# A change to a kernel

A Trainium2 kernel in Tile. Each change is traced through the code before it is run; then its result is given, and at the end why.

## The inputs

From the reference program:

~~~python
D_MODEL = 1024
BATCH = 1
SEQ = 256
DEPTH = 1
D_SSM = 512
SSM_GROUP = 16
N_SSM_GROUPS = D_SSM // SSM_GROUP
SSM_STATE = 64
N_ATT_HEADS = 8
ATT_HEAD_DIM = 64
D_ATT = N_ATT_HEADS * ATT_HEAD_DIM
D_MIX = D_SSM + D_ATT
D_IN_PROJ = D_SSM + 3 * D_ATT
MOBA_BLOCK = 256
MOBA_TOPK = 3
Q_CHUNK = 32
PEER_HEADS = 8
PEER_KEY_DIM = 256
PEER_HALF = PEER_KEY_DIM // 2
PEER_N_KEYS = 128
PEER_N_EXPERTS = PEER_N_KEYS * PEER_N_KEYS
PEER_TOPK = 16
TOKEN_CHUNK = 128
LN_EPS = 1e-5
DN_ALPHA = (2.0 * DEPTH) ** 0.25
DN_BETA = (8.0 * DEPTH) ** -0.25
NEG = -1e30
kernel_name = "hymba_s5_moba_peer_deepnorm"
~~~

The reference program's inputs, by name, type and shape:

~~~text
x: float32 [1, 256, 1024]
w_in: float32 [1, 1024, 2048]
ssm_a_re: float32 [1, 32, 64]
ssm_a_im: float32 [1, 32, 64]
ssm_log_dt: float32 [1, 32]
ssm_b_re: float32 [1, 32, 64, 16]
ssm_b_im: float32 [1, 32, 64, 16]
ssm_c_re: float32 [1, 32, 16, 64]
ssm_c_im: float32 [1, 32, 16, 64]
ssm_d: float32 [1, 32, 16]
ssm_w_glu: float32 [1, 512, 512]
w_out: float32 [1, 1024, 1024]
ln1_g: float32 [1, 1024]
ln1_b: float32 [1, 1024]
peer_w_q: float32 [1, 1024, 2048]
peer_sub_keys: float32 [1, 8, 2, 128, 128]
peer_u: float32 [1, 16384, 1024]
peer_v: float32 [1, 16384, 1024]
ln2_g: float32 [1, 1024]
ln2_b: float32 [1, 1024]
~~~

## The kernel

This version passes the check below. Parts that the changes do not touch are left out, as marked.

~~~python
import math
from contextlib import ExitStack
from itertools import chain
import concourse.bass as bass
import concourse.tile as tile
from concourse import mybir
F32 = mybir.dt.float32
F32R = mybir.dt.float32r
BF = mybir.dt.bfloat16
F16 = mybir.dt.float16
I32 = mybir.dt.int32
U32 = mybir.dt.uint32
AF = mybir.ActivationFunctionType
OP = mybir.AluOpType
AX = mybir.AxisListType
PSUM = bass.MemoryType.PSUM
D = 1024
T = 256
ND = D // 128
NPAIR = 16
NCH = 64
NK = 128
NHEAD = 8
TOPK = 16
LN_EPS = 1e-5
ALPHA = 2.0 ** 0.25
LOG2E = 1.0 / math.log(2.0)
LN2_HI = 0.693359375
LN2_LO = math.log(2.0) - LN2_HI
SC = (0.5 ** (1.0 / 3.0) * 3.0 / 8.0) ** 0.2
GSC = 2.0 ** 14
MAGIC = 1.5 * 2.0 ** 23
PI2_1 = 6.28125
PI2_2 = math.floor((2.0 * math.pi - PI2_1) * 2.0 ** 20) / 2.0 ** 20
PI2_3 = 2.0 * math.pi - PI2_1 - PI2_2
NEGBIG = -1e30
def f32(ap):
    return ap.bitcast(F32)
CFG = dict(order='mask prm zero u par b q min e1 k e0 rt c0 c kin rot s0 v a0 s1 a0 o0 a1 a1 a1 a1 a0 a0 a1 a0 o1 glu',
           u='VVVP',
           q='PPPV',
           k='VPVV',
           v='PPPV',
           glu='VV',
           wo='VPPPVVVV',
           post='VV',
           yt='AAAAVVVVVVVPVVVV',
           sst=0,
           late=[7],
           cp='PP')
def layer(ctx, tc, I, out, tap=None, upto=None):
    nc = tc.nc
    V, S, P, PE = nc.vector, nc.scalar, nc.gpsimd, nc.tensor
    const = ctx.enter_context(tc.tile_pool(name="const", bufs=1))
    stream = ctx.enter_context(tc.tile_pool(name="stream", bufs=1))
    RAWB, HIB, LOB = 4, 3, 3
    def load(src):
        raw = stream.tile([128, 1024], F32, tag="raw", bufs=RAWB, name="raw")
        nc.sync.dma_start(raw, src.rearrange("p a b -> p (a b)") if len(src.shape) == 3 else src)
        return raw
    def split(raw, eng=V, hi=None, lo=None):
        if hi is None:
            hi = stream.tile([128, 1024], F32R, tag="hi", bufs=HIB, name="hi")
            lo = stream.tile([128, 1024], F32R, tag="lo", bufs=LOB, name="lo")
        S.copy(hi, raw)
        eng.tensor_tensor(lo, raw, f32(hi), op=OP.subtract)
        return hi, lo
    ident = const.tile([128, 128], F32, name="ident")
    iotal = const.tile([128, TOPK, TOPK], BF, name="iotal")
    i1T = const.tile([128, T], F16, name="i1T")
    i2T = const.tile([128, T], F16, name="i2T")
    gT = const.tile([128, 2, T], F16, name="gT")
    GT = 8
    iotaq = const.tile([128, 128, 2], F16, name="iotaq")
    dram = ctx.enter_context(tc.tile_pool(name="dram", bufs=1, space=bass.MemoryType.DRAM))
    res_d = dram.tile([2, 128, D], F32, name="res_d")
    with tc.tile_pool(name="ip", bufs=1) as ip:
        di = ip.tile([128, 128], I32, name="di")
        P.iota(di, pattern=[[1, 128]], base=0, channel_multiplier=-1)
        V.tensor_scalar(ident, di, 0.0, None, op0=OP.is_equal)
        P.iota(iotaq, pattern=[[1, 128], [0, 2]], base=0, channel_multiplier=0,
               allow_small_or_imprecise_dtypes=True)
        P.iota(iotal, pattern=[[1, TOPK], [0, TOPK]], base=0, channel_multiplier=0,
               allow_small_or_imprecise_dtypes=True)
    ps = ctx.enter_context(tc.tile_pool(name="ps", bufs=1, space=PSUM))
    def pbank(shape):
        return ps.tile(shape, F32, tag="w", bufs=4, name="pw")
    def sbank(shape):
        return ps.tile(shape, F32, tag="s", bufs=2, name="psb")
    def abank(shape):
        return ps.tile(shape, F32, tag="a", bufs=2, name="pa")
    with ExitStack() as px:
        keep = px.enter_context(tc.tile_pool(name="keep", bufs=1))
        mixh = keep.tile([128, 8, T], F32R, name="mixh")
        mixl = keep.tile([128, 8, T], F32R, name="mixl")
        def wload(src, eng=V):
            return split(load(src), eng)
        with ExitStack() as mx:
            sb = mx.enter_context(tc.tile_pool(name="sb", bufs=1))
            def eng(g, i):
                return P if CFG[g][i] == "P" else V
            prm = sb.tile([128, 1088], F32, name="prm")
            xTh = const.tile([128, ND, T], F32R, tag="xh", name="xTh")
            xTl = const.tile([128, ND, T], F32R, tag="xl", name="xTl")
            def w_in(blk, q):
                return I["w_in"][blk, :, 2 * q:2 * q + 2, :]
            def halves_of(raw, src):
                src = src.rearrange("p a b -> p (a b)")
                for h in range(2):
                    c = slice(512 * h, 512 * h + 512)
                    yield nc.sync.dma_start(raw[:, c], src[:, c])
            raws = [stream.tile([128, 1024], F32, tag="raw", bufs=RAWB, name="raw") for _ in range(2)]
            for _ in zip(halves_of(raws[0], I["xT"][:, 0:4, :]), halves_of(raws[1], w_in(0, 0))):
                pass
            x2 = load(I["xT"][:, 4:8, :])
            w0 = [stream.tile([128, 1024], F32R, tag=t, bufs=n, name=t)
                  for t, n in (("hi", HIB), ("lo", LOB))]
            xv = [x.rearrange("p a t -> p (a t)") for x in (xTh, xTl)]
            for h in range(2):
                c = slice(512 * h, 512 * h + 512)
                split(raws[0][:, c], V, xv[0][:, c], xv[1][:, c])
                split(raws[1][:, c], eng("u", 0), w0[0][:, c], w0[1][:, c])
            split(x2, V, xv[0][:, 1024:], xv[1][:, 1024:])
            ahead = {(0, 0): w0}
            U = sb.tile([128, NPAIR, 2, 32], F32, name="U")
            Uv = U.rearrange("p a b c -> p a (b c)")
            qk = sb.tile([128, 2, 4, T], F32, name="qk")
            def tokproj(blk, pt, eng):
                for q in range(4):
                    hi, lo = ahead.get((blk, q)) or wload(w_in(blk, q), eng[q])
                    for x, w in ((xTh, hi), (xTl, hi), (xTh, lo)):
                        for k in range(2):
                            for b in range(2):
                                d = 2 * q + k
                                PE.matmul(pt[b], x[:, d, 128 * b:128 * b + 128],
                                          w[:, 512 * k:512 * k + 512],
                                          start=d == 0 and x is xTh and w is hi,
                                          stop=d == 7 and w is lo)
            def chproj(blk, scale, eng):
                pt = [pbank([128, 2, T])[:, 0] for _ in range(4)]
                for q in range(4):
                    hi, lo = wload(w_in(blk, q), eng[q])
                    for x, w in ((xTh, hi), (xTl, hi), (xTh, lo)):
                        for k in range(2):
                            d = 2 * q + k
                            for m in range(4):
                                c = slice(512 * k + 128 * m, 512 * k + 128 * m + 128)
                                PE.matmul(pt[m], w[:, c], x[:, d],
                                          start=d == 0 and x is xTh and w is hi,
                                          stop=d == 7 and w is lo)
                for m in range(4):
                    S.activation(qk[:, blk - 1, m], pt[m], AF.Copy, scale=scale)
            pw = sb.tile([128, 40, NPAIR], F32, name="pw")
            pi = sb.tile([128, NPAIR], I32, name="pi")
            Lam = sb.tile([128, 2, NPAIR, 4], F32, name="Lam")
            LamB = sb.tile([128, 2, NPAIR, 3], F32, name="LamB")
            nreg = [0]
            def reg():
                nreg[0] += 1
                return pw[:, nreg[0] - 1]
            def tt(a, b, op, o=None):
                o = reg() if o is None else o
                V.tensor_tensor(o, a, b, op=op)
                return o
            def mul(a, b, o=None):
                return tt(a, b, OP.mult, o)
            def ts(a, s1, op0, s2=None, op1=None, o=None):
                o = reg() if o is None else o
                if op1 is None:
                    V.tensor_scalar(o, a, s1, None, op0=op0)
                else:
                    V.tensor_scalar(o, a, s1, s2, op0=op0, op1=op1)
                return o
            def stt(a, s, b, op0, op1, o=None):
                o = reg() if o is None else o
                V.scalar_tensor_tensor(o, a, s, b, op0=op0, op1=op1)
                return o
            t0, t1, t2 = reg(), reg(), reg()
            def exp_(x):
                x = ts(x, -87.0, OP.max, 88.0, OP.min, o=t0)
                k = ts(x, LOG2E, OP.mult, MAGIC, OP.add, o=t1)
                k = ts(k, MAGIC, OP.subtract, o=t1)
# ... lines 183 to 189 left out
                V.tensor_copy(pi, e)
                return stt(a, 1.0, f32(pi), OP.add, OP.mult)
            def sincos(th):
                n = ts(th, 1.0 / (2.0 * math.pi), OP.mult, MAGIC, OP.add, o=t1)
# ... lines 194 to 211 left out
                co = ts(co, -2.0, OP.mult, 1.0, OP.add, o=co)
                return si, co
            def cmul(ar, ai, br, bi, dst=(None, None)):
                rr = mul(ar, br, o=dst[0])
                ii = mul(ai, bi, o=t0)
                rr = tt(rr, ii, OP.subtract, o=rr)
                ri = mul(ar, bi, o=dst[1])
                ir = mul(ai, br, o=t0)
                ri = tt(ri, ir, OP.add, o=ri)
                return rr, ri
            def lam(k):
                return Lam[:, 0, :, k - 1], Lam[:, 1, :, k - 1]
            def s5_params():
                are, aim, ldt = (prm[:, 16 * n:16 * n + 16] for n in range(3))
                dt = exp_(ldt)
                rho = exp_(mul(are, dt))
# ... lines 228 to 250 left out
                w2 = cmul(co, si, co, si)
                w4 = cmul(*w2, *w2, dst=(rot[:, 0, :, 0], rot[:, 1, :, 0]))
                return (fr, fi), r4
            Bbd = sb.tile([128, 2, NPAIR, 4, 32], F32, name="Bbd")
            Cbd = sb.tile([128, 2, NPAIR, 5, 32], F32, name="Cbd")
            MinT = sb.tile([128, 2, NPAIR, 128], F32, name="MinT")
            Kin = sb.tile([128, NPAIR, 128], F32, name="Kin")
            big = [sb.tile([128, 1024], F32, name=f"big{n}") for n in range(4)]
            rot = sb.tile([128, 2, NPAIR, NCH], F32, name="rot")
            def bc(x, n):
                return x[:, :, None].to_broadcast([128, NPAIR, n])
            def powers(L, n, xr, xi, dst, k0, sg, EE, tmp):
                v = [b[:, :256 * n].rearrange("p (a k h) -> p a k h", k=n, h=16) for b in tmp]
                sh = [128, NPAIR, n, 16]
                lr, li = (L[:, i, :, :, None].to_broadcast(sh) for i in range(2))
                if sg < 0:
                    nl = sb.tile([128, NPAIR, n], F32, name="nl")
# ... lines 268 to 270 left out
                for i, (a, b) in enumerate(((xr, xi), (xi, xr))):
                    E = EE[i]
                    p, q = (v[(2 * i + k) % len(v)] for k in range(2))
                    E.tensor_tensor(p, a, nlr if i and sg < 0 else lr, op=OP.mult)
                    E.tensor_tensor(q, b, li, op=OP.mult)
                    for g in range(2):
                        sl = slice(64 * g, 64 * g + 64)
                        o = dst[sl, i, :, k0:k0 + n, 16 * g:16 * g + 16]
                        E.tensor_tensor(o, p[sl], q[sl],
                                        op=OP.add if i and sg > 0 else OP.subtract)
            bre, bim, cre, cim = (prm[:, 48 + 256 * n:304 + 256 * n].rearrange("p (a h) -> p a h", h=16)
                                  for n in range(4))
            halves = [slice(64 * g, 64 * g + 64) for g in range(2)]
            def s5_b(f):
                Bc = sb.tile([128, 2, NPAIR, 16], F32, tag="Bc", name="Bc")
# ... lines 286 to 296 left out
            def s5_min():
                for ri in range(2):
                    for a in range(4):
                        pt = sbank([128, 4, 128])
                        for i in range(4):
                            PE.transpose(pt[:, i], Bbd[:, ri, 4 * a + i].rearrange("p j g -> p (j g)"),
                                         ident)
                        if a % 2:
                            V.tensor_copy(MinT[:, ri, 4 * a:4 * a + 4], pt)
                        else:
                            S.copy(MinT[:, ri, 4 * a:4 * a + 4], pt)
            def s5_c0():
                for i in range(2):
                    for g, sl in enumerate(halves):
                        S.activation(Cbd[sl, i, :, 0, 16 * g:16 * g + 16], (cre, cim)[i][sl],
                                     AF.Copy, scale=-1.0 if i else 1.0)
            def s5_c():
                tmp = [sb.tile([128, 1024], F32, tag=t, name="cp") for t in ("yT", "dU")]
                powers(Lam, 4, cre, cim, Cbd, 1, -1.0, (eng("cp", 0), eng("cp", 1)), tmp)
            def s5_rot():
                n = 1
                while n < NCH:
                    wr, wi = rot[:, 0, :, n - 1:n], rot[:, 1, :, n - 1:n]
                    a = [b[:, :NPAIR * n].rearrange("p (a h) -> p a h", h=n) for b in big]
                    w = [x.to_broadcast([128, NPAIR, n]) for x in (wr, wi)]
                    src = [rot[:, i, :, 0:n] for i in range(2)]
                    V.tensor_tensor(a[0], src[0], w[0], op=OP.mult)
                    V.tensor_tensor(a[1], src[1], w[1], op=OP.mult)
                    V.tensor_tensor(rot[:, 0, :, n:2 * n], a[0], a[1], op=OP.subtract)
                    V.tensor_tensor(a[2], src[0], w[1], op=OP.mult)
                    V.tensor_tensor(a[3], src[1], w[0], op=OP.mult)
                    V.tensor_tensor(rot[:, 1, :, n:2 * n], a[2], a[3], op=OP.add)
                    n *= 2
            Rt = sb.tile([128, NPAIR, NCH], F32, name="Rt")
            def s5_rt(r4):
                S.copy(Rt[:, :, 1:], bc(r4, NCH - 1))
            def s5_kin():
                Dd = sb.tile([128, 2, T], F32, tag="prob", bufs=2, name="Dd")
                Dd = Dd[0:32].rearrange("p a b -> p (a b)").rearrange("p (a g) -> p a g", g=32)
                V.tensor_tensor(Dd, ident[0:32, None, 0:32].to_broadcast([32, NPAIR, 32]),
                                prm[0:32, 1072:1088, None].to_broadcast([32, NPAIR, 32]), op=OP.mult)
                for a in range(4):
                    pt = pbank([128, 4, 128])
                    for i in range(4):
                        m = 4 * a + i
                        for ri in range(2):
                            PE.matmul(pt[0:32, i], Bbd[:, ri, m, 3],
                                      Cbd[:, ri, m, 0:4].rearrange("p j g -> p (j g)"),
                                      start=ri == 0, stop=ri == 1)
# ... lines 346 to 354 left out
            def s5_e(h):
                e = [(sbank, abank)[h]([128, 8, NCH]) for _ in range(2)]
                for ri in range(2):
                    for a in range(8):
                        PE.matmul(e[ri][:, a], MinT[:, ri, 8 * h + a], Uv[:, 8 * h + a],
                                  start=True, stop=True)
                return e
            def s5_scan(h, e, Sst):
                er, ei = e
                sl = slice(8 * h, 8 * h + 8)
                c_, s_ = rot[:, 0, sl], rot[:, 1, sl]
                V.tensor_tensor(b4[0][:, sl], er, c_, op=OP.mult)
                V.tensor_tensor(b4[1][:, sl], ei, s_, op=OP.mult)
# ... lines 368 to 370 left out
                V.tensor_tensor(b4[2][:, sl], b4[2][:, sl], b4[3][:, sl], op=OP.subtract)
                fl = slice(512 * h, 512 * h + 512)
                for d in (1, 3):
                    V.tensor_tensor_scan(big[d][:, fl], Rt.rearrange("p a c -> p (a c)")[:, fl],
                                         big[d - 1][:, fl], 0.0, op0=OP.mult, op1=OP.add)
                zr, zi = b4[1][:, sl], b4[3][:, sl]
                E = CFG["post"][h]
# ... lines 378 to 380 left out
                E = P if E == "P" else V
                x = b4[0][:, sl] if E is V else zx[:, 0, sl]
                y = b4[2][:, sl] if E is V else zx[:, 1, sl]
                E.tensor_tensor(x, zr, s_, op=OP.mult)
                E.tensor_tensor(y, zi, c_, op=OP.mult)
                E.tensor_tensor(Sst[:, 1, sl, 1:], x, y, op=OP.add)
            def s5_out(h, Sst, yT):
                pt = sbank([128, 8, NCH])
                for i in range(8):
                    a = 8 * h + i
                    PE.matmul(pt[:, i], Kin[:, a], Uv[:, a], start=True, stop=False)
                    for ri in range(2):
                        PE.matmul(pt[:, i], Cbd[:, ri, a, 1:5].rearrange("p j g -> p (j g)"),
                                  Sst[:, ri, a, 0:NCH], start=False, stop=ri == 1)
                yb = big[0][:, 512 * h:512 * h + 512]
                Y = big[0].rearrange("p (k q b c) -> p k q b c", q=4, b=2, c=32)
                S.activation(yb, pt.rearrange("p a c -> p (a c)"), AF.Gelu_apprx_tanh)
                for j in range(4):
                    for q in range(4):
                        o, i = (yT[32 * q:32 * q + 32, 2 * h:2 * h + 2, :, j, :],
                                Y[32 * j:32 * j + 32, 2 * h:2 * h + 2, q])
                        e = CFG["yt"][4 * j + q]
                        S.copy(o, i) if e == "A" else (P if e == "P" else V).tensor_copy(o, i)
            def glu(yT):
                yv = yT.rearrange("p k b j c -> p k (b j c)")
                yh = sb.tile([128, 4, T], F32R, tag="big2", name="yh")
                yl = sb.tile([128, 4, T], F32R, tag="big3", name="yl")
                for h in range(2):
                    sl = slice(2 * h, 2 * h + 2)
                    S.copy(yh[:, sl], yv[:, sl])
                    V.tensor_sub(yl[:, sl], yv[:, sl], f32(yh[:, sl]))
                W = [wload(I["w_glu"][:, 2 * i:2 * i + 2, :], eng("glu", i)) for i in range(2)]
                for m in range(4):
                    pt = sbank([128, 2, T])[:, 0]
                    for k in range(4):
                        hi, lo = W[k // 2]
                        c = slice(512 * (k % 2) + 128 * m, 512 * (k % 2) + 128 * m + 128)
                        PE.matmul(pt, hi[:, c], yh[:, k], start=k == 0, stop=False)
                        PE.matmul(pt, hi[:, c], yl[:, k], start=False, stop=False)
                        PE.matmul(pt, lo[:, c], yh[:, k], start=False, stop=k == 3)
                    sg = big[1][:, 256 * m:256 * m + 256]
                    S.activation(sg, pt, AF.Tanh, scale=0.5)
                    V.scalar_tensor_tensor(sg, sg, 1.0, yv[:, m], op0=OP.add, op1=OP.mult)
                    S.activation(mixh[:, m], sg, AF.Copy, scale=0.5)
                    V.scalar_tensor_tensor(mixl[:, m], sg, 0.5, f32(mixh[:, m]), op0=OP.mult,
                                           op1=OP.subtract)
            mb = sb.tile([128, 128], BF, name="mb")
            identb = sb.tile([128, 128], BF, name="identb")
            def masks():
                pq = sb.tile([128, 1], F32, name="pq")
                kp = sb.tile([128, 4, 32], F32, name="kp")
                P.iota(kp, pattern=[[1, 4], [4, 32]], base=0, channel_multiplier=0,
                       allow_small_or_imprecise_dtypes=True)
                for j in range(4):
                    P.iota(pq[32 * j:32 * j + 32], pattern=[[0, 1]], base=j, channel_multiplier=4,
                           allow_small_or_imprecise_dtypes=True)
                V.tensor_scalar(mb, kp.rearrange("p j c -> p (j c)"), pq, NEGBIG,
                                op0=OP.is_gt, op1=OP.mult)
                V.tensor_copy(identb, ident)
            rs = sb.tile([128, 2, 8], F32, name="rs")
            def attend(b, vn):
                nk = b + 1
                w = 128 * nk
                po = pbank([128, 8, 64])
                for n in range(4):
                    heads = [4 * (n // 2) + n % 2 + 2 * i for i in range(2)]
                    r = slice(64 * (n % 2), 64 * (n % 2) + 64)
                    pt = pbank([128, 2, T])
                    for i, h in enumerate(heads):
                        for kb in range(nk):
                            o = pt[:, i, 128 * kb:128 * kb + 128]
                            PE.matmul(o, qk[r, 0, h // 2, 128 * b:128 * b + 128],
                                      qk[r, 1, h // 2, 128 * kb:128 * kb + 128],
                                      start=True, stop=kb != b)
                            if kb == b:
                                PE.matmul(o, identb, mb, start=False, stop=True)
                    mx_ = sb.tile([128, 2], F32, tag="mx", bufs=2, name="mx_")
                    V.tensor_reduce(mx_, pt[:, :, :w], axis=AX.X, op=OP.max, negate=True)
                    p = sb.tile([128, 2, T], F32, tag="prob", bufs=2, name="p")
                    for i, h in enumerate(heads):
                        S.activation(p[:, i, :w], pt[:, i, :w], AF.Exp, bias=mx_[:, i:i + 1],
                                     accum_out=rs[:, b, h:h + 1])
                    pp = abank([128, 2, T])
                    for i in range(2):
                        for kb in range(nk):
                            PE.transpose(pp[:, i, 128 * kb:128 * kb + 128],
                                         p[:, i, 128 * kb:128 * kb + 128], ident)
                    pT = sb.tile([128, 2, T], F32, tag="pT", bufs=2, name="pT")
                    S.copy(pT[:, :, :w], pp[:, :, :w])
                    for i, h in enumerate(heads):
                        for kb in range(nk):
                            PE.matmul(po[:, h], pT[:, i, 128 * kb:128 * kb + 128],
                                      vn[:, kb, 64 * h:64 * h + 64],
                                      start=kb == 0, stop=kb == nk - 1)
                    yield
                ri = sb.tile([128, 8], F32, tag="ri", bufs=2, name="ri")
                V.reciprocal(ri, rs[:, b])
                att = sb.tile([128, 512], F32, tag="Bc", bufs=1, name="att")
                V.tensor_tensor(att.rearrange("p (h d) -> p h d", d=64), po,
                                ri[:, :, None].to_broadcast([128, 8, 64]), op=OP.mult)
                pt = pbank([128, 4, 128])
                for k in range(4):
                    PE.transpose(pt[:, k], att[:, 128 * k:128 * k + 128], ident)
                tk = slice(128 * b, 128 * b + 128)
                S.copy(mixh[:, 4:, tk], pt)
                V.tensor_sub(mixl[:, 4:, tk], pt, f32(mixh[:, 4:, tk]))
            M = {}
            zx = sb.tile([128, 2, NPAIR, NCH], F32, tag="zx", name="zx") if "P" in CFG["post"] else None
            def do(w):
                if w == "prm":
                    nc.sync.dma_start(prm, I["prm"])
                elif w == "zero":
                    V.memset(Bbd, 0.0)
                    P.memset(Cbd, 0.0)
                    P.memset(Kin, 0.0)
                    P.memset(Rt[:, :, 0:1], 0.0)
                elif w == "u":
                    pu = [pbank([128, 512]) for _ in range(2)]
                    tokproj(0, pu, [eng("u", q) for q in range(4)])
                    for b in range(2):
                        V.transpose(U[:, :, b, :], pu[b].rearrange("p (a g) -> p a g", g=32))
                elif w == "q":
                    chproj(1, 0.125, [eng("q", q) for q in range(4)])
                elif w == "k":
                    chproj(2, 1.0, [eng("k", q) for q in range(4)])
                elif w == "v":
                    pv = [pbank([128, 512]) for _ in range(2)]
                    tokproj(3, pv, [eng("v", q) for q in range(4)])
                    M["v"] = vn = sb.tile([128, 2, 512], F32, tag="dU", name="vn")
                    for b in range(2):
                        S.copy(vn[:, b], pv[b])
                elif w == "par":
                    M["p"] = s5_params()
                elif w == "b":
                    s5_b(M["p"][0])
                elif w == "c0":
                    s5_c0()
                elif w == "c":
                    s5_c()
                elif w == "rt":
                    s5_rt(M["p"][1])
                elif w == "rot":
                    s5_rot()
                elif w == "min":
                    s5_min()
                elif w == "kin":
                    s5_kin()
                elif w in ("e0", "e1"):
                    M[w] = s5_e(int(w[1]))
                elif w in ("s0", "s1"):
                    if "S" not in M:
                        M["S"] = sb.tile([128, 2, NPAIR, NCH + 1], F32, tag="Sst" if CFG["sst"] else "Bbd", name="Sst")
                        P.memset(M["S"][:, :, :, 0:1], 0.0)
                    s5_scan(int(w[1]), M["e" + w[1]], M["S"])
                elif w in ("o0", "o1"):
                    if "y" not in M:
                        M["y"] = sb.tile([128, 4, 2, 4, 32], F32, tag="yT", name="yT")
                    s5_out(int(w[1]), M["S"], M["y"])
                elif w == "mask":
                    masks()
                elif w in ("a0", "a1"):
                    if w not in M:
                        M[w] = attend(int(w[1]), M["v"])
                    next(M[w], None)
                elif w == "glu":
                    glu(M["y"])
                else:
                    raise ValueError(w)
            for w in CFG["order"].split():
                do(w)
            if tap:
                tap("U", U); tap("yT", M["y"]); tap("qk", qk); tap("Sst", M["S"]); tap("mixh", f32(mixh))
            po = [[pbank([128, 512]) for _ in range(2)] for _ in range(2)]
            LATE = CFG["late"]
            W3 = sb.tile([128, 4, 1024], F32R, tag="MinT", name="W3")
            def out_mm(b, k, w, cs=(0, 1)):
                tk = slice(128 * b, 128 * b + 128)
                hi, lo = w
                for j, (x, y) in enumerate(((mixh, hi), (mixl, hi), (mixh, lo))):
                    for c in cs:
                        PE.matmul(po[b][c], x[:, k, tk], y[:, 512 * c:512 * c + 512],
                                  start=k == 4 and j == 0, stop=k == 3 and j == 2)
            W = {}
            for k in (4, 5, 6, 7):
                if k in LATE:
                    r = W3[:, 2 * (k - 6):2 * (k - 6) + 2]
                    W[k] = split(load(I["w_out"][:, k, :]), eng("wo", k), r[:, 0], r[:, 1])
                else:
                    W[k] = wload(I["w_out"][:, k, :], eng("wo", k))
                for b in range(1 if k in LATE else 2):
                    out_mm(b, k, W[k])
            for k in range(2):
                W[k] = wload(I["w_out"][:, k, :], eng("wo", k))
            W2 = sb.tile([128, 4, 1024], F32R, tag="Bbd", name="W2")
            for k in range(2):
                W[2 + k] = split(load(I["w_out"][:, 2 + k, :]), eng("wo", 2 + k), W2[:, 2 * k], W2[:, 2 * k + 1])
            gz = sb.tile([128, 4, D], F32, tag="Cbd", name="gz")
            g1 = gz[:, 0:2]
            for i, n in enumerate(("ln1_g", "ln1_b")):
                nc.sync.dma_start(g1[:, i], I[n].to_broadcast([128, D]))
            h1b = sb.tile([128, 2, D], F32, tag="rot", name="h1b")
            xh = const.tile([128, ND, T], F32R, tag="xh", name="xh")
            xl = const.tile([128, ND, T], F32R, tag="xl", name="xl")
            st = {}
            def ln_stats(b):
                xn = load(I["xn"][b])
                z = gz[:, 2 + b]
                for c in range(2):
                    V.scalar_tensor_tensor(z[:, 512 * c:512 * c + 512], xn[:, 512 * c:512 * c + 512],
                                           ALPHA, po[b][c], op0=OP.mult, op1=OP.add)
                st[b] = norm_stats(nc, sb, z)
            def ln_apply(b):
                mean, nstd = st[b]
                z, h1 = gz[:, 2 + b], h1b[:, b]
                for c in range(2):
                    cs = slice(512 * c, 512 * c + 512)
                    S.activation(h1[:, cs], z[:, cs], AF.Identity, bias=mean, scale=-1.0)
                    P.tensor_tensor(h1[:, cs], h1[:, cs], g1[:, 0, cs], op=OP.mult)
                for c in range(2):
                    cs = slice(512 * c, 512 * c + 512)
                    V.scalar_tensor_tensor(h1[:, cs], h1[:, cs], nstd, g1[:, 1, cs], op0=OP.mult,
                                           op1=OP.add)
                    pt = st[b, c] = sbank([128, 4, 128])
                    for i in range(4):
                        k = 4 * c + i
                        PE.transpose(pt[:, i], h1[:, 128 * k:128 * k + 128], ident)
                    S.copy(xh[:, 4 * c:4 * c + 4, 128 * b:128 * b + 128], pt)
                nc.sync.dma_start(res_d[b], h1)
                if tap:
                    tap(f"h1_{b}", h1)
            def ln_low(b):
                for c in range(2):
                    o = slice(4 * c, 4 * c + 4), slice(128 * b, 128 * b + 128)
                    V.tensor_sub(xl[:, o[0], o[1]], st[b, c], f32(xh[:, o[0], o[1]]))
            for k in range(4):
                out_mm(0, k, W[k])
# ... lines 617 to 625 left out
    if upto == 'mixer':
        return
    actp = ctx.enter_context(tc.tile_pool(name="actp", bufs=1))
    HALF = NK // 2
    act = [None, None]
    act[0] = actp.tile([128, HALF, T], F32, tag="a0", name="act0")
    with ExitStack() as rx:
        sb = rx.enter_context(tc.tile_pool(name="rt", bufs=1))
        sco = sb.tile([128, 2, 16, NK], F32, name="sco")
        tops = [sb.tile([128, 16, TOPK], F32, tag="tops", bufs=2, name="tops") for _ in range(2)]
        topi = [sb.tile([128, 16, TOPK], U32, tag="topi", bufs=2, name="topi") for _ in range(2)]
        def top16(vals, idx, src, n, tag):
            tmp = sb.tile([128, n], F32, tag=tag, bufs=2, name="tmp")
            V.max(vals[:, 0:8], src)
            V.max_index(idx[:, 0:8], vals[:, 0:8], src)
            V.match_replace(tmp, vals[:, 0:8], src, -3.0e38)
            V.max(vals[:, 8:16], tmp)
            V.max_index(idx[:, 8:16], vals[:, 8:16], tmp)
        EARLY = 16
        PACE = lambda i: 1
        keys = sb.tile([128, 16, NK], F32, name="keys")
        nc.sync.dma_start(keys, I["keys"])
        def scores(hc, qT):
            for b in range(2):
                pss = pbank([128, NK])
                PE.matmul(pss, qT[:, 128 * b:128 * b + 128], keys[:, hc], start=True, stop=True)
                S.copy(sco[:, b, hc], pss)
                if hc < EARLY:
                    top16(tops[b][:, hc], topi[b][:, hc], sco[:, b, hc], NK, "t1")
        late = None
        for hc in range(16):
            hi, lo = split(load(I["w_q"][hc]), P if hc in (0, 1, 2) or hc % 4 == 3 else V)
            pt = abank([128, 2, T])[:, 0]
            dense(PE, pt, hi, lo, xh, xl, xl if hc == 0 else lo)
            qT = sb.tile([128, T], F32, tag="qT", bufs=2, name="qT")
            S.copy(qT, pt)
# ... lines 662 to 667 left out
        def u_pair(i):
            pt = sbank([128, 2, T])
            for r in range(2):
                hi, lo = split(load(I["u"][i + r]), P if r else V)
                dense(PE, pt[:, r], hi, lo, xh, xl)
            S.activation(act[0][:, i:i + 2], pt, AF.Gelu_apprx_tanh)
        gn = sb.tile([128, 2, 128], F32, name="gn")
        i1n = sb.tile([128, 2, 128], F32, name="i1n")
        i2n = sb.tile([128, 2, 128], F32, name="i2n")
        def route(b):
            for hc in range(EARLY, 16):
                yield top16(tops[b][:, hc], topi[b][:, hc], sco[:, b, hc], NK, "t1")
            topf = sb.tile([128, 16, TOPK], BF, tag="topf", bufs=1, name="topf")
            V.tensor_copy(topf, topi[b])
            cand = sb.tile([128, 8, 16, 16], F32, tag="c0", bufs=1, name="cand")
            tv = tops[b].rearrange("p (h c) k -> p h c k", c=2)
            fv = topf.rearrange("p (h c) k -> p h c k", c=2)
            sh = [128, 8, 16, 16]
            yield V.tensor_tensor(cand, tv[:, :, 0, :, None].to_broadcast(sh),
                                  tv[:, :, 1, None, :].to_broadcast(sh), op=OP.add)
            best = sb.tile([128, 8, 16], F32, tag="best", bufs=1, name="best")
            pos = sb.tile([128, 8, 16], U32, tag="pos", bufs=1, name="pos")
            for h in range(8):
                yield top16(best[:, h], pos[:, h], cand[:, h].rearrange("p a b -> p (a b)"), 256, "t2")
            ab = sb.tile([128, 2, 8, 16], U32, tag="ab", bufs=1, name="ab")
            abf = sb.tile([128, 2, 8, 16], BF, tag="abf", bufs=1, name="abf")
            V.tensor_scalar(ab[:, 0], pos, 4, None, op0=OP.logical_shift_right)
            V.tensor_scalar(ab[:, 1], pos, 15, None, op0=OP.bitwise_and)
            yield V.tensor_copy(abf, ab)
            for c, dst in ((0, i1n), (1, i2n)):
                eq = sb.tile(sh, BF, tag="c1", bufs=1, name="eq")
                yield V.tensor_tensor(eq, abf[:, c, :, None, :].to_broadcast(sh),
                                      iotal[:, None].to_broadcast(sh), op=OP.is_equal)
                yield V.tensor_tensor(eq, eq, fv[:, :, c, :, None].to_broadcast(sh), op=OP.mult)
# ... lines 702 to 705 left out
            df = sb.tile([128, 8, 16], F32, tag="df", bufs=1, name="df")
# ... lines 707 to 709 left out
            sm = sb.tile([128, 8], F32, tag="sm", bufs=1, name="sm")
# ... lines 711 to 720 left out
            gr = sb.tile([128, 128], F32, tag="gr", bufs=1, name="gr")
# ... lines 722 to 731 left out
        for _ in routing:
            pass
    actp1 = ctx.enter_context(tc.tile_pool(name="actp1", bufs=1))
    act[1] = actp1.tile([128, HALF, T], F32, tag="a1", name="act1")
    with tc.tile_pool(name="gk", bufs=1) as gk:
        def gates(t0, done):
            t = slice(t0, t0 + GT)
            sh = [128, GT // 2, 128, 2]
            o1 = gk.tile(sh, F16, tag="o1", bufs=2, name="o1")
            eq = gk.tile(sh, F16, tag="eq", bufs=1, name="eq")
            o2 = gk.tile([128, 2] + sh[1:], F16, tag="o2", bufs=2, name="o2")
            io = iotaq[:, None].to_broadcast(sh)
            def over(x):
                return x.rearrange("p (a b) -> p a b", b=2)[:, :, None, :].to_broadcast(sh)
# ... lines 746 to 765 left out
        def spread(n, total, done):
            return min(total, -(-total * (n + 1) // done))
        made = 0
        for n in range(HALF // 2):
# ... lines 770 to 783 left out
            raw = gk.tile([128, 2, T], F32, tag="ga", bufs=2, name="ga")
            S.activation(raw[:, :, :m1], pt[:, :, :m1], AF.Gelu_apprx_tanh)
            P.tensor_tensor(a[:, :, :m1], a[:, :, :m1], raw[:, :, :m1], op=OP.mult)
    wk = ctx.enter_context(tc.tile_pool(name="wk", bufs=1))
    acc = [[pbank([128, 512]) for _ in range(2)] for _ in range(2)]
    def v_split(half, i, own=None):
        hi, lo, wh, wl = own or (None, None) + tuple(
            wk.tile([128, T], F32R, tag=t, bufs=2, name=t) for t in ("wh", "wl"))
        hi, lo = split(load(I["v"][half * HALF + i]), V, hi, lo)
        S.copy(wh, act[half][:, i])
        V.tensor_sub(wl, act[half][:, i], f32(wh))
        return hi, lo, wh, wl
    def v_mm(b, t, first, last, cs=(0, 1)):
        hi, lo, wh, wl = t
        tk = slice(128 * b, 128 * b + 128)
        for j, (x, w) in enumerate(((wh, hi), (wl, hi), (wh, lo))):
            for c in cs:
                PE.matmul(acc[b][c], x[:, tk], w[:, 512 * c:512 * c + 512],
                          start=first and j == 0, stop=last and j == 2)
    def v_tile(half, i):
        t = v_split(half, i)
        for b in range(2):
            v_mm(b, t, half == 0 and i == 0, False)
    for i in range(HALF):
        v_tile(0, i)
    tail = actp.tile([128, HALF, T], F32, tag="a0", name="tail")
# ... lines 810 to 813 left out
    LAST = 4
    for i in range(HALF - LAST):
        v_tile(1, i)
    xs = [const.tile([128, 2, 1024], F32R, tag=t, name="vx") for t in ("xh", "xl")]
    last = [v_split(1, HALF - LAST + i, None if i < 2 else
                    (xs[0][:, i - 2], xs[1][:, i - 2]) + tuple(
                        wk.tile([128, T], F32R, tag=t, bufs=2, name="wx") for t in ("wx", "wy")))
            for i in range(LAST)]
    st = {}
    def ln_stats(b):
        z = tl[:, 4 + 2 * b]
        for c in range(2):
            V.scalar_tensor_tensor(z[:, 512 * c:512 * c + 512], tl[:, 2 + b, 512 * c:512 * c + 512],
                                   ALPHA, acc[b][c], op0=OP.mult, op1=OP.add)
        st[b] = norm_stats(nc, wk, z)
# ... lines 829 to 832 left out
        for e, lo, hi in parts:
# ... lines 834 to 836 left out
        for e, lo, hi in parts:
# ... lines 838 to 852 left out
    ln_apply(1)
def dense(PE, pt, hi, lo, xh, xl, last=None, beside=None):
    order = [(hi, xh), (hi, xl), (lo, xh)]
    if last is xl:
        order = [(hi, xh), (lo, xh), (hi, xl)]
    for n, (w, x) in enumerate(order):
        for d in range(ND):
            PE.matmul(pt, w[:, 128 * d:128 * d + 128], x[:, d], start=n == 0 and d == 0,
                      stop=n == 2 and d == ND - 1)
            if beside is not None and d % 4 == 3:
                next(beside, None)
def norm_stats(nc, pool, z):
    V = nc.vector
    st = pool.tile([128, 2, 6], F32, tag="st", bufs=2, name="st")
    for c in range(2):
        V.bn_stats(st[:, c], z[:, 512 * c:512 * c + 512])
    mv = pool.tile([128, 2], F32, tag="mv", bufs=2, name="mv")
    V.bn_aggr(mv, st)
    w = pool.tile([128, 6], F32, tag="nw", bufs=2, name="w")
    wi = pool.tile([128, 1], I32, tag="nwi", bufs=2, name="wi")
# ... lines 873 to 876 left out
    V.tensor_scalar(a, y0, y0, v, op0=OP.mult, op1=OP.mult)
    V.scalar_tensor_tensor(a, a, -10.0 / 3.0 * SC ** 2, a, op0=OP.add, op1=OP.mult)
    V.scalar_tensor_tensor(y, a, 5.0 * SC ** 4, y0, op0=OP.add, op1=OP.mult)
    V.tensor_scalar(a, y, y, v, op0=OP.mult, op1=OP.mult)
    V.scalar_tensor_tensor(r, a, -3.0 * (8.0 / 3.0 * SC ** 5) ** 2, y, op0=OP.add, op1=OP.mult)
    return mv[:, 0:1], r
def layout(inp):
    import numpy as np
    A = {k: np.asarray(v) for k, v in inp.items()}
# ... lines 886 to 897 left out
    def gp(a):
        return a.reshape(NPAIR, 128).T
# ... lines 900 to 911 left out
def kernel(**inputs):
# ... lines 913 to 917 left out
    args = {k: nc.dram_tensor("in_" + k, a.shape, mybir.dt.from_np(a.dtype), kind="ExternalInput").ap()
            for k, a in arrays.items()}
    out = nc.dram_tensor("out_0", (2, 128, D), F32, kind="ExternalOutput").ap()
# ... lines 921 to 928 left out
~~~

## The check

Each version is built for the chip and then run in the instruction-level simulator with its race detector on. The run must end, and the outputs must be finite and agree with the reference within bounds. A version can fail by a data race, a semaphore race, a deadlock, NaN or inf, wrong values, a read of memory that it has not written, or a refusal by the build. The simulator fills memory that was never written with NaN and refuses most reads of bytes that still belong to an earlier tile. Tile gives a tile its slot at its first write; tiles of one tag take their slots in the order in which the code first writes them, while other ready work may be reordered; a deadlock over slots is found when the kernel is built. The race detector takes semaphore waits and drains, with what follows from them, as order. Queue order serves between TensorE's matmuls and transposes, except in the row-tile case below; on another engine it does not order a compute instruction's write after an earlier compute instruction's read, whatever the distance. It also counts as data races, when nothing orders them, two engines on one PSUM bank and 32-partition quadrant, reads included; two matmuls from different row tiles of one tiling mode into one bank and quadrant; and two Pool instructions in which different Q7 cores both read or both write the same 16 partitions, the cores being counted from each operand's start partition. A wait on an engine's compute instruction covers its earlier compute instructions. Most reads of SBUF or PSUM bytes last written under another tensor's name are refused, padding included.

## Change 1, to the kernel above

~~~diff
--- before.py
+++ after.py
@@ -36,18 +36,14 @@
 NEGBIG = -1e30
 def f32(ap):
     return ap.bitcast(F32)
-CFG = dict(order='mask prm zero u par b q min e1 k e0 rt c0 c kin rot s0 v a0 s1 a0 o0 a1 a1 a1 a1 a0 a0 a1 a0 o1 glu',
-           u='VVVP',
-           q='PPPV',
-           k='VPVV',
-           v='PPPV',
+CFG = dict(order='zero mask u par b min q rt rot e0 v e1 k c0 s0 c kin s1 a0 a0 a0 a0 o0 a1 a1 a1 a1 o1 glu',
            glu='VV',
            wo='VPPPVVVV',
            post='VV',
            yt='AAAAVVVVVVVPVVVV',
            sst=0,
            late=[7],
-           cp='PP')
+           cp='VV')
 def layer(ctx, tc, I, out, tap=None, upto=None):
     nc = tc.nc
     V, S, P, PE = nc.vector, nc.scalar, nc.gpsimd, nc.tensor
@@ -100,54 +96,45 @@
             def eng(g, i):
                 return P if CFG[g][i] == "P" else V
             prm = sb.tile([128, 1088], F32, name="prm")
-            xTh = const.tile([128, ND, T], F32R, tag="xh", name="xTh")
-            xTl = const.tile([128, ND, T], F32R, tag="xl", name="xTl")
+            xT = const.tile([128, ND, T], F32, tag="xh", name="xT")
+            nc.sync.dma_start(prm[:, 0:48], I["prm"][:, 0:48])
+            for q in range(4):
+                nc.sync.dma_start(xT[:, 2 * q:2 * q + 2], I["xT"][:, 2 * q:2 * q + 2, :])
+                if q == 0:
+                    w0 = stream.tile([128, 1024], F32, tag="raw", bufs=RAWB, name="raw")
+                    for k in range(2):
+                        nc.sync.dma_start(w0[:, 512 * k:512 * k + 512], I["w_in"][0, :, k, :])
+            nc.sync.dma_start(prm[:, 48:], I["prm"][:, 48:])
+            ahead = {(0, 0): w0}
+            spot = [0]
             def w_in(blk, q):
-                return I["w_in"][blk, :, 2 * q:2 * q + 2, :]
-            def halves_of(raw, src):
-                src = src.rearrange("p a b -> p (a b)")
-                for h in range(2):
-                    c = slice(512 * h, 512 * h + 512)
-                    yield nc.sync.dma_start(raw[:, c], src[:, c])
-            raws = [stream.tile([128, 1024], F32, tag="raw", bufs=RAWB, name="raw") for _ in range(2)]
-            for _ in zip(halves_of(raws[0], I["xT"][:, 0:4, :]), halves_of(raws[1], w_in(0, 0))):
-                pass
-            x2 = load(I["xT"][:, 4:8, :])
-            w0 = [stream.tile([128, 1024], F32R, tag=t, bufs=n, name=t)
-                  for t, n in (("hi", HIB), ("lo", LOB))]
-            xv = [x.rearrange("p a t -> p (a t)") for x in (xTh, xTl)]
-            for h in range(2):
-                c = slice(512 * h, 512 * h + 512)
-                split(raws[0][:, c], V, xv[0][:, c], xv[1][:, c])
-                split(raws[1][:, c], eng("u", 0), w0[0][:, c], w0[1][:, c])
-            split(x2, V, xv[0][:, 1024:], xv[1][:, 1024:])
-            ahead = {(0, 0): w0}
+                if (blk, q) in ahead:
+                    return ahead[blk, q]
+                t, n = (("raw", RAWB), ("hi", HIB), ("lo", LOB))[spot[0] % 3]
+                spot[0] += 1
+                w = stream.tile([128, 1024], F32, tag=t, bufs=n, name="w")
+                nc.sync.dma_start(w, I["w_in"][blk, :, 2 * q:2 * q + 2, :].rearrange("p a b -> p (a b)"))
+                return w
             U = sb.tile([128, NPAIR, 2, 32], F32, name="U")
             Uv = U.rearrange("p a b c -> p a (b c)")
             qk = sb.tile([128, 2, 4, T], F32, name="qk")
-            def tokproj(blk, pt, eng):
+            def tokproj(blk, pt):
                 for q in range(4):
-                    hi, lo = ahead.get((blk, q)) or wload(w_in(blk, q), eng[q])
-                    for x, w in ((xTh, hi), (xTl, hi), (xTh, lo)):
-                        for k in range(2):
-                            for b in range(2):
-                                d = 2 * q + k
-                                PE.matmul(pt[b], x[:, d, 128 * b:128 * b + 128],
-                                          w[:, 512 * k:512 * k + 512],
-                                          start=d == 0 and x is xTh and w is hi,
-                                          stop=d == 7 and w is lo)
-            def chproj(blk, scale, eng):
+                    w = w_in(blk, q)
+                    for k in range(2):
+                        d = 2 * q + k
+                        for b in range(2):
+                            PE.matmul(pt[b], xT[:, d, 128 * b:128 * b + 128],
+                                      w[:, 512 * k:512 * k + 512], start=d == 0, stop=d == 7)
+            def chproj(blk, scale):
                 pt = [pbank([128, 2, T])[:, 0] for _ in range(4)]
                 for q in range(4):
-                    hi, lo = wload(w_in(blk, q), eng[q])
-                    for x, w in ((xTh, hi), (xTl, hi), (xTh, lo)):
-                        for k in range(2):
-                            d = 2 * q + k
-                            for m in range(4):
-                                c = slice(512 * k + 128 * m, 512 * k + 128 * m + 128)
-                                PE.matmul(pt[m], w[:, c], x[:, d],
-                                          start=d == 0 and x is xTh and w is hi,
-                                          stop=d == 7 and w is lo)
+                    w = w_in(blk, q)
+                    for k in range(2):
+                        d = 2 * q + k
+                        for m in range(4):
+                            c = slice(512 * k + 128 * m, 512 * k + 128 * m + 128)
+                            PE.matmul(pt[m], w[:, c], xT[:, d], start=d == 0, stop=d == 7)
                 for m in range(4):
                     S.activation(qk[:, blk - 1, m], pt[m], AF.Copy, scale=scale)
             pw = sb.tile([128, 40, NPAIR], F32, name="pw")
@@ -487,25 +474,23 @@
             M = {}
             zx = sb.tile([128, 2, NPAIR, NCH], F32, tag="zx", name="zx") if "P" in CFG["post"] else None
             def do(w):
-                if w == "prm":
-                    nc.sync.dma_start(prm, I["prm"])
-                elif w == "zero":
+                if w == "zero":
                     V.memset(Bbd, 0.0)
                     P.memset(Cbd, 0.0)
                     P.memset(Kin, 0.0)
                     P.memset(Rt[:, :, 0:1], 0.0)
                 elif w == "u":
-                    pu = [pbank([128, 512]) for _ in range(2)]
-                    tokproj(0, pu, [eng("u", q) for q in range(4)])
+                    pu = [abank([128, 512]) for _ in range(2)]
+                    tokproj(0, pu)
                     for b in range(2):
                         V.transpose(U[:, :, b, :], pu[b].rearrange("p (a g) -> p a g", g=32))
                 elif w == "q":
-                    chproj(1, 0.125, [eng("q", q) for q in range(4)])
+                    chproj(1, 0.125)
                 elif w == "k":
-                    chproj(2, 1.0, [eng("k", q) for q in range(4)])
+                    chproj(2, 1.0)
                 elif w == "v":
-                    pv = [pbank([128, 512]) for _ in range(2)]
-                    tokproj(3, pv, [eng("v", q) for q in range(4)])
+                    pv = [sbank([128, 512]) for _ in range(2)]
+                    tokproj(3, pv)
                     M["v"] = vn = sb.tile([128, 2, 512], F32, tag="dU", name="vn")
                     for b in range(2):
                         S.copy(vn[:, b], pv[b])
~~~

### Trace

1. Hunks, in order.
 - CFG: `order` goes from `... c0 c kin rot s0 v a0 s1 ...` to `zero mask u par b min q rt rot e0 v e1 k c0 s0 c kin s1 a0 ...`. `prm` and the u/q/k/v engine strings go, and `cp` becomes `'VV'`.
 - Input load: one F32 `xT` under tag "xh" replaces `xTh`/`xTl`. `prm` is loaded in two pieces. `w0` takes tag "raw". `w_in` now returns an unsplit F32 tile, rotating over tags raw, hi and lo.
 - `tokproj`/`chproj`: one F32 matmul pass replaces the three F32R passes.
 - `do`: the "prm" branch goes. `u` takes its two banks from tag "a", and `v` takes its two from tag "s".

2. Input bytes. `prm[:, 0:48]` and `prm[:, 48:]` together cover columns 0 to 1087. `xT` is filled by four DMAs, `2*q:2*q+2` for q = 0..3, which is d = 0..7. `w0` is filled by k = 0 and k = 1, columns 0:512 and 512:1024. Every byte is written under its own name before its first read. The old word "prm" is absent from the new order, so `raise ValueError(w)` is not reached.

3. Does any removed name survive? `wload` stays defined and is still used by `glu` and the output projection. The printed `eng` calls use "glu", "wo" and "cp", and all three keys remain. `xTh`/`xTl` have no printed reader after this hunk, since the later tiles are `xh`/`xl`. This closes on those lines.

4. Weight rotation. The u block takes w0 for q=0, then raw, hi, lo for q=1..3. The q block takes raw, hi, lo, raw; v takes hi, lo, raw, hi; k takes lo, raw, hi, lo. Each tile is 4096 bytes per partition, the same as the old tiles under those tags, with 4, 3 and 3 slots. Each is read only by its own matmuls, which free it. No hold arises here.

5. Operands. `PE.matmul(pt[b], xT[...], w[...])` has both inputs in F32 in SBUF and a 512-column F32 output, 2048 bytes, exactly one bank. In `tokproj` d=0 starts and d=7 (q=3, k=1) stops each bank. `chproj` does the same for four separate banks. The 128-row operands are full height, so no different row tiles meet in one bank.

6. PSUM tag "a": `u` takes both slots, and its two `V.transpose` reads release them. `e1` then takes both. The printed part of `s5_scan` reads e tiles in the multiplies into `b4` (lines 368 to 370 are left out). No circular need shows between `u` and `e1`.

7. PSUM tag "s": `e0` takes both slots, and `v` comes next in order, also on "s". So `pv` waits until `s0` has read `er` and `ei`. Is that a cycle? The printed reads in `s0`, such as `V.tensor_tensor(b4[0][:, sl], er, c_, ...)`, need e0 and rot and write `b4`. They need nothing from `v`, and ready work may be reordered ahead. The two reads shown therefore form no cycle by themselves.

8. SBUF tag "Bbd": `M["S"]` is made at `s0` with tag "Bbd", since `sst=0`. The Bbd tile is still read by `kin`, now later: `PE.matmul(pt[0:32, i], Bbd[:, ri, m, 3], ...)`. A tile's release depends on all its accessors, so the first write of Sst, `P.memset(M["S"][:, :, :, 0:1], 0.0)`, must follow kin's matmuls. Kin does not read Sst, so this is a delay only, provided kin itself can run.

9. Can kin run? Its rhs is `Cbd[:, ri, m, 0:4]`. Slot 0 comes from `c0`, and slots 1 to 3 come from `s5_c` through `powers(Lam, 4, cre, cim, Cbd, 1, ...)`. Some lines of `powers` are left out, but the printed ones write `p` and `q` in the temporaries and then `dst[sl, i, :, k0:k0 + n, ...]` from them.

10. The temporaries: `tmp = [sb.tile(..., tag=t, name="cp") for t in ("yT", "dU")]`. The pool has `bufs=1` and no override, so "dU" has one slot. With `len(v)` = 2, `v[(2 * i + k) % len(v)]` gives p = v[0] and q = v[1] for i=0 and again for i=1. So q, in the "dU" tile, is written by `E.tensor_tensor(q, b, li, op=OP.mult)` before any Cbd slot 1..4 is written.

11. Who holds "dU" at that point? `v` makes `vn = sb.tile([128, 2, 512], F32, tag="dU", name="vn")` and writes it by `S.copy(vn[:, b], pv[b])`. In the old order c stood before v, so the temporary went first and was freed by powers itself. In the new order v precedes c, so vn has the slot first and the cp tile must wait for vn's release.

12. When is vn released? Its readers are in `attend`: `PE.matmul(po[:, h], pT[...], vn[:, kb, 64 * h:64 * h + 64], ...)`. These occur in all four a0 trips and all four a1 trips. The last is n=3 of a1, with kb = 0 and 1. All of them follow kin in the order.

13. Could the attends run ahead of c and kin, closing the suspicion? Their data needs are qk, vn and the masks, none from Cbd, so data alone allows it. But `attend` opens with `po = pbank([128, 8, 64])` and each trip takes `pt = pbank([128, 2, T])`, both tag "w". Kin takes `pt = pbank([128, 4, 128])` four times under that tag, earlier in code. Tiles of one tag are first written in code order, so the attend's banks cannot be first written before kin's. The four slots do not help, because the constraint is on order.

14. Following the loop: kin's first "w" write needs Cbd slot 1; that needs powers' q in "dU"; "dU" needs vn released; vn needs the po matmuls of a0 and a1; those write po in a "w" bank, whose first write comes after kin's. The loop returns to its start. Switching `cp` from P to V changes no edge of it. No choice among ready instructions opens it.

15. Remaining places. The temporary under "yT" precedes `M["y"]`, as before. `rot` precedes both scans, and `rt` follows `par`, so their inputs are present. The F32 replacement drops the low-part splits without dropping precision in the operands. These add no earlier build failure.

16. Weighing: the single-slot "dU" taken by vn before cp, combined with kin standing before the attends on tag "w", makes a wait cycle on every schedule. It should be found when the slots are assigned at build, before any value or race can be judged. The forecast is a deadlock.

Verdict before the run: it deadlocks (chance of passing: 4 in 100).

### Result

The version deadlocked.

~~~text
DeadlockException: Deadlock detected!
Tile Sst_535 (needed by I-536, InstMemset from kernel.py::518) is waiting for a slot of tag 'Bbd' of pool 'sb' (bufs=1); all of that tag's slots are held by Bbd_107.
Tile gz_1058 (needed by I-1059, InstDMACopy from kernel.py::565) is waiting for a slot of tag 'Cbd' of pool 'sb' (bufs=1); all of that tag's slots are held by Cbd_108.
Tile cp_552 (needed by I-556, InstTensorTensor from kernel.py::262) is waiting for a slot of tag 'dU' of pool 'sb' (bufs=1); all of that tag's slots are held by vn_462.
Tile hi_993 (needed by I-995, InstTensorCopy from kernel.py::61) is waiting for a slot of tag 'hi' (without tag= or offset=, a tile's tag is its name) of pool 'stream' (bufs=3); all of that tag's slots are held by hi_890, hi_896, hi_975.
Tile raw_1050 (needed by I-1051, InstDMACopy from kernel.py::55) is waiting for a slot of tag 'raw' (without tag= or offset=, a tile's tag is its name) of pool 'stream' (bufs=4); all of that tag's slots are held by raw_1009, raw_1037, raw_1043, raw_991.
If the tiles on a line above must be live at the same time, raise bufs= for their tag or give some of them another tag.
  line 906, in kernel: with tile.TileContext(nc) as tc:
~~~

## Trying a fix

Steps 10 to 14 found this fault: the message has cp_552 waiting for tag 'dU', whose one slot vn_462 holds. Sst_535 behind Bbd_107 is the wait of step 8. The repair frees "dU" before `v`, so `c` moves ahead of `v`, costing no space.

~~~diff
--- before.py
+++ after.py
@@ -37,5 +37,5 @@
 def f32(ap):
     return ap.bitcast(F32)
-CFG = dict(order='zero mask u par b min q rt rot e0 v e1 k c0 s0 c kin s1 a0 a0 a0 a0 o0 a1 a1 a1 a1 o1 glu',
+CFG = dict(order='zero mask u par b min q rt rot e0 c v e1 k c0 s0 kin s1 a0 a0 a0 a0 o0 a1 a1 a1 a1 o1 glu',
            glu='VV',
            wo='VPPPVVVV',
~~~

The temporaries of `c` need only `Lam`, `prm` and the zeroed `Cbd`, so they use and free "dU" before `vn` is written. `kin` then has its operands, and Bbd can be released to Sst. `c0` writes slot 0 only, so following `c` is harmless. The remaining risk is Sst being created before `kin` in code, or a value or race fault that the deadlock hid; both look small. Chance of passing: 85 in 100.

The patched version read memory that it had not written, or went out of bounds.

~~~text
RuntimeError: Attempt to read data for sbuf tensor mixh_85 (id: 13) accessed memory that's uninitialized
~~~

### A second try, on top of the first

The deadlock is gone, and a fault that it hid now shows: a read of `mixh_85` met bytes never written. `glu` writes its slices 0 to 3. Slices 4 to 7 are written only by `S.copy(mixh[:, 4:, tk], pt)` in `attend`, after a loop of four passes that each end in `yield`. Each `next(M[w], None)` runs to one yield, so the tail needs a fifth call. The old order has five `a0` and five `a1`; the change's order has four of each. Both tails, with their `mixl` writes, are therefore never emitted, while `out_mm` starts at k=4 and reads both tensors. The repair must supply a fifth step of each generator. It is placed directly after the fourth, so that each block closes before the next begins.

~~~diff
--- before.py
+++ after.py
@@ -37,5 +37,5 @@
 def f32(ap):
     return ap.bitcast(F32)
-CFG = dict(order='zero mask u par b min q rt rot e0 c v e1 k c0 s0 kin s1 a0 a0 a0 a0 o0 a1 a1 a1 a1 o1 glu',
+CFG = dict(order='zero mask u par b min q rt rot e0 c v e1 k c0 s0 kin s1 a0 a0 a0 a0 a0 o0 a1 a1 a1 a1 a1 o1 glu',
            glu='VV',
            wo='VPPPVVVV',
~~~

The fifth calls emit the reciprocal, the scaling, the transposes and the writes of `mixh[:, 4:]` and `mixl[:, 4:]` for both token blocks. The tail takes one more "w" bank beside `po`, within four slots, and the single "Bc" slot is free after `s5_b` and again after the first tail's transposes. What remains is a value or race fault in code that the run had not reached; the output projection is unchanged, so this is unlikely. Chance of passing: 90 in 100.

The patched version passed the check.

The runs confirm both cures: the first try's move ended the deadlock, and the fifth steps ended the unwritten read. The two added steps were not tested apart, and the patched version was not run on a chip. The patch cures the faults and keeps `kin` after `s0`; it gives up having `v` before `c`, so the copy into `vn` now waits for the temporary. A separate tag for the temporaries of `s5_c` is another place, if space allows. That the "Bc" slot is free after `s5_b`, and that the temporaries of `c` need only `Lam`, `prm` and `Cbd`, rests partly on left-out lines.

## Why change 1 failed

A one-slot tag goes to the tile written first in code order, and it comes free only after that tile's last access. If that access also stands, under another tag, behind work that needs the waiter, the wait closes on itself. The order of first writes is given with the check, and step 8 names the release. In the first kernel `c` and `kin` stood before `v`, so the temporary was written and released before `vn` asked for the slot.

The second fault has its own rule: a generator runs its tail only on the call after its last `yield`. The first kernel's order names `a0` and `a1` five times each, so both tails were emitted there.

On a chip. The build stops while the instructions are being ordered, so no program exists and nothing reaches a chip.

The trace in hindsight. The forecast was right. Steps 10 to 14 decided it, and the message confirms the dU and Bbd holds; that kin's banks under "w" block the attends stays unnamed by it. Steps 7, 8 and 9 lean on partly omitted bodies of `s5_scan`, `s5_kin` and `powers`.

A second fault was missed. Step 12 counts "all four a0 trips and all four a1 trips" without asking whether four calls finish the generator. The run of the first try showed the fault once the build went through, and the patched version, with five calls of each, passes.

To carry over. When a change reorders stages that share the slots of a tag, follow which tiles now take the slots first and whether their last accesses sit behind the waiter, through data or through another tag's first-write order. Here the tag had one slot. When stages are generators, also count their `next` calls against their yields plus the tail.
